# A change to a kernel

A Trainium2 kernel in raw Bass. Each change is traced through the code before it is run; then its result is given, and at the end why.

## The inputs

From the reference program:

~~~python
D_MODEL = 1024
BATCH = 1
SEQ = 256
DEPTH = 2
GRID_W = 64
CTX_LEN = 256
HEAD_DIM = 64
ROPE_THETA = 10000.0
Q_BLOCK = 128
EPS = 1e-6
A_HEADS = D_MODEL // (2 * HEAD_DIM)
A_KV_HEADS = 2
A_GROUP = A_HEADS // A_KV_HEADS
B_HEADS = D_MODEL // (4 * HEAD_DIM)
AB_SPLITS = (A_HEADS * HEAD_DIM, A_KV_HEADS * HEAD_DIM, A_KV_HEADS * HEAD_DIM,
             B_HEADS * 2 * HEAD_DIM, B_HEADS * 2 * HEAD_DIM, B_HEADS * 2 * HEAD_DIM)
AB_IN = sum(AB_SPLITS)
AB_OUT = A_HEADS * HEAD_DIM + B_HEADS * 2 * HEAD_DIM
C_HEADS = D_MODEL // HEAD_DIM
NA_ROWS = 8
NA_COLS = 16
PEER_HEADS = 8
PEER_N_KEYS = 128
PEER_N_EXPERTS = PEER_N_KEYS * PEER_N_KEYS
PEER_TOPK = 16
PEER_QDIM = 256
PEER_CHUNK = 128
kernel_name = "hybrid_diffusion_gqa_diffattn_natten_peer"
_drawn_inputs = setup_inputs
def setup_inputs(seed: int = 0) -> dict:
    key = jax.random.key(seed)
    ks = jax.random.split(key, 24)
    n_even = (DEPTH + 1) // 2
    n_odd = DEPTH // 2
    f32 = jnp.float32
    nrm = lambda k, shape, s: jax.random.normal(k, shape, f32) * s
    gain = lambda k, shape: 1.0 + 0.05 * jax.random.normal(k, shape, f32)
    return {
        "x": nrm(ks[0], (BATCH, SEQ, D_MODEL), 1.0),
        "c": nrm(ks[1], (BATCH, D_MODEL), 1.0),
        "ctx": nrm(ks[2], (BATCH, CTX_LEN, D_MODEL), 1.0),
        "c_ctx": nrm(ks[3], (D_MODEL,), 1.0),
        "ada_w": nrm(ks[4], (DEPTH, D_MODEL, 6 * D_MODEL), D_MODEL ** -0.5),
        "ada_b": nrm(ks[5], (DEPTH, 6 * D_MODEL), 0.02),
        "norm_g": gain(ks[6], (DEPTH, 2, D_MODEL)),
        "ab_w_in": nrm(ks[7], (n_even, D_MODEL, AB_IN), D_MODEL ** -0.5),
        "ab_w_out": nrm(ks[8], (n_even, AB_OUT, D_MODEL), AB_OUT ** -0.5),
        "a_q_norm": gain(ks[9], (n_even, HEAD_DIM)),
        "a_k_norm": gain(ks[10], (n_even, HEAD_DIM)),
        "b_q_norm": gain(ks[11], (n_even, HEAD_DIM)),
        "b_k_norm": gain(ks[12], (n_even, HEAD_DIM)),
        "b_lambda": nrm(ks[13], (n_even, 4, HEAD_DIM), 0.1),
        "b_subln": gain(ks[14], (n_even, 2 * HEAD_DIM)),
        "c_w_in": nrm(ks[15], (n_odd, D_MODEL, 3 * C_HEADS * HEAD_DIM), D_MODEL ** -0.5),
        "c_w_out": nrm(ks[16], (n_odd, C_HEADS * HEAD_DIM, D_MODEL), (C_HEADS * HEAD_DIM) ** -0.5),
        "c_q_norm": gain(ks[17], (n_odd, HEAD_DIM)),
        "c_k_norm": gain(ks[18], (n_odd, HEAD_DIM)),
        "c_rpb": nrm(ks[19], (n_odd, C_HEADS, 2 * NA_ROWS - 1, 2 * NA_COLS - 1), 0.2),
        "peer_w_q": nrm(ks[20], (DEPTH, D_MODEL, PEER_HEADS * PEER_QDIM), D_MODEL ** -0.5),
        "peer_keys": nrm(ks[21], (DEPTH, PEER_HEADS, 2, PEER_N_KEYS, PEER_QDIM // 2), (PEER_QDIM // 2) ** -0.5),
        "peer_u": nrm(ks[22], (DEPTH, PEER_N_EXPERTS, D_MODEL), D_MODEL ** -0.5),
        "peer_v": nrm(ks[23], (DEPTH, PEER_N_EXPERTS, D_MODEL), 0.1),
    }
def setup_inputs(seed=0):
    import zlib
    import numpy as np
    out = dict(_drawn_inputs(seed))
    spreads = {}
    factors = {'norm_g': 3.122,
     'a_q_norm': 8.0,
     'a_k_norm': 8.0,
     'b_q_norm': 8.0,
     'b_k_norm': 8.0,
     'b_lambda': 8.0,
     'b_subln': 2.734,
     'c_q_norm': 8.0,
     'c_k_norm': 8.0,
     'c_rpb': 8.0}
    for name, (base, spread) in spreads.items():
        noise = np.random.default_rng([zlib.crc32(name.encode()), seed]).standard_normal(out[name].shape)
        drawn = base * np.exp(spread * noise) if base else spread * noise
        out[name] = __import__('jax').numpy.asarray(drawn.astype(out[name].dtype))
    for name, factor in factors.items():
        out[name] = (out[name] * factor).astype(out[name].dtype)
    return out
~~~

## The kernel

This version passes the check below. Parts that the changes do not touch are left out, as marked.

~~~python
import math
from contextlib import ExitStack
import numpy as np
import concourse.bass as bass
from concourse import mybir
F32 = mybir.dt.float32
U32 = mybir.dt.uint32
ALU = mybir.AluOpType
ACT = mybir.ActivationFunctionType
AX_X = mybir.AxisListType.X
P = 128
D = 1024
KD = D // P
# ... lines 14 to 16 left out
NCH = (SEQ + CTX_LEN) // P
LAYERS = 2
HD = 64
GRID_W = 64
EPS = 1e-6
A_HEADS, A_KV, B_HEADS = 8, 2, 4
AB_IN = 2304
A_K0, A_V0, B_Q0, B_K0, B_V0 = 512, 640, 768, 1280, 1792
C_HEADS = 16
NA_COLS = 16
HEADS, NKEYS, TOPK = 8, 128, 16
# ... lines 28 to 30 left out
LOWEST = -3.0e38
# ... lines 32 to 39 stand in the diff
def constants():
# ... lines 41 to 57 left out
def take(eng, sem, n=1):
    eng.wait_ge(sem, n)
    eng.sem_inc(sem, -n)
class Chain:
    def __init__(self, eng, sem):
        self.eng, self.sem, self.n = eng, sem, 0
    def add(self, ins):
        ins.then_inc(self.sem, 1)
        self.n += 1
    def wait(self):
        self.eng.wait_ge(self.sem, self.n)
    def link(self, ins):
        self.add(ins)
        self.wait()
    def reset(self):
        self.wait()
        self.eng.sem_clear(self.sem)
        self.n = 0
def build(nc, a, out):
    ctx = ExitStack()
    with ctx:
        def sb(name, shape, dt=F32):
            return ctx.enter_context(nc.sbuf_tensor(name, shape, dt))
        def sem(name):
            return ctx.enter_context(nc.semaphore(name))
        xs = sb("xs", [P, NCH, D])
        mb = sb("mb", [P, 2, 3, D])
        grow = sb("grow", [P, D])
        h = sb("h", [P, NCH, D])
        o = h
        ring_w = sb("ring_w", [P, 2, KD, 512])
        hT = sb("hT", [P, KD, NCH * P])
        big = sb("big", [P, 17408])
        small = sb("small", [P, 5632])
        QKT0, QRY0 = 10240, 13312
        qkT = big[:, QKT0:QKT0 + 14 * 512].rearrange("p (t n) -> p t n", t=14)
# ... lines 94 to 98 left out
        kdup = small[:, 1024:2048].rearrange("p (c n) -> p c n", c=NCH)
        prob = small[:, 2048:3072].rearrange("p (s n) -> p s n", s=2)
# ... lines 101 to 107 stand in the diff
        work = small[:, 4096:4352].rearrange("p (s n) -> p s n", s=2)
        work2 = small[:, 4352:4608].rearrange("p (s n) -> p s n", s=2)
# ... lines 110 to 118 stand in the diff
        cth = small[0:16, P:2 * P]
        ident = sb("ident", [P, P])
# ... lines 121 to 124 left out
        gains = sb("gains", [P, 6, HD])
# ... lines 126 to 134 stand in the diff
        hss = sb("hss", [P, NCH * 16])
# ... lines 136 to 148 left out
        idxu = sb("idxu", [P, TURN, TOPK], U32)
        idxv = sb("idxv", [P, TURN, TOPK], U32)
# ... lines 151 to 156 left out
        ps = ctx.enter_context(nc.psum_tensor("ps", [P, 8, 512], F32))
        mod_dram = nc.dram_tensor("mod_scratch", [LAYERS, 2, 6 * D], F32, kind="Internal").ap()
        skew_dram = nc.dram_tensor("skew_scratch", [C_HEADS * NEAR, GRID_W, SKEW], F32, kind="Internal").ap()
        const_in = sem("const_in")
        c_in = sem("c_in")
# ... lines 162 to 167 stand in the diff
        pad_in = sem("pad_in")
        skew_out = sem("skew_out")
        bias_in = [sem(f"bias_in{s}") for s in range(BIAS_SLOTS)]
        keys_in = [sem(f"keys_in{n}") for n in range(LAYERS)]
        u_in = [sem(f"u_in{s}") for s in range(RING)]
        v_in = [sem(f"v_in{s}") for s in range(RING)]
        out_done = sem("out_done")
        w_free = [sem(f"w_free{s}") for s in range(2)]
        bank_free = [sem(f"bank_free{b}") for b in range(8)]
        mod01_free = sem("mod01_free")
# ... lines 178 to 183 stand in the diff
        modrow_rdy = sem("modrow_rdy")
        pad_rdy = sem("pad_rdy")
# ... lines 186 to 193 stand in the diff
        sq_rdy = sem("sq_rdy")
        ss_rdy = sem("ss_rdy")
# ... lines 196 to 229 left out
        own_v = sem("own_v")
        own_a = sem("own_a")
        own_t = sem("own_t")
        ADA_TILES = 6 * D // 512
        chunks_out = [NCH, LAT]
        groups = [n * HEADS for n in chunks_out]
# ... lines 236 to 244 stand in the diff
        def qcol(n, c, col):
# ... lines 246 to 248 left out
        def units(n):
# ... lines 250 to 266 left out
                                          last=hh % 8 == 7 and c == 1, first=hh % 8 == 0 and c == 0))
# ... lines 268 to 274 stand in the diff
        def kT(n, u):
# ... lines 276 to 287 left out
        def spread(vec, n):
            return bass.AP(tensor=vec.tensor, offset=vec.offset, ap=[[0, P], [1, n]])
        block = ctx.enter_context(nc.Block())
        @block.sync
        def _(sp):
            sp.dma_start(crow[0:8, :], a["c"].rearrange("a (k p) -> (a k) p", p=P)).then_inc(c_in, 16)
            sp.dma_start(crow[8:16, :], a["c_ctx"].rearrange("(k p) -> k p", p=P)).then_inc(c_in, 16)
            consts = [(ident, a["ident"]), (iota, a["iota"]), (win_mask, a["win_mask"]),
                      (rope_c, a["rope_c"].rearrange("(c p) n -> p c n", p=P)),
# ... lines 297 to 306 stand in the diff
            def load_ada(n, first, last):
                src = a["ada_w"][n].rearrange("(k p) m -> p k m", p=P)
# ... lines 309 to 327 stand in the diff
                    sp.dma_start(mb[:, s, slot:slot + rows, :].rearrange("p r n -> p (r n)"),
                                 spread(src, rows * D)).then_inc(done, 16)
# ... lines 330 to 345 stand in the diff
                with sp.Fori(0, 2) as i:
                    for slot in range(2):
                        load_tile(slot, wi[:, :, bass.ds(i * (2 * width) + (2 + slot) * width, width)], width)
                if n == 0:
                    take(sp, pad_rdy)
                    sp.dma_start(pad[:, 48:48 + 31], a["rpb_near"]).then_inc(pad_in, 16)
                    sp.wait_ge(pad_in, 16)
# ... lines 353 to 365 stand in the diff
                            src = bass.AP(tensor=skew_dram.tensor,
                                          offset=(hh * NEAR + 1 - odd) * GRID_W * SKEW + GRID_W - 1,
# ... lines 368 to 372 left out
                sp.dma_start(keys, a["peer_keys"][n].rearrange("h q n d -> n (h q) d")).then_inc(keys_in[n], 16)
                wq = a["peer_w_q"][n].rearrange("(k p) m -> p k m", p=P)
                with sp.Fori(0, 2) as i:
                    for slot in range(2):
                        load_tile(slot, wq[:, :, bass.ds(i * 1024 + slot * 512, 512)], 512)
# ... lines 378 to 395 stand in the diff
                if v:
# ... lines 397 to 416 stand in the diff
            own = Chain(act, own_a)
            def copy(dst, src):
                return nc.scalar.activation(dst, src, ACT.Copy)
            def tr_out(dst, width=512, shape=None):
                b = 6 + bank[0] % 2
                bank[0] += 1
                take(act, tr_rdy)
                src = ps[:, b, 0:width]
                if shape:
                    src = src.rearrange("p (t n) -> p t n", t=shape)
                copy(dst, src).then_inc(bank_free[b], 1)
            def rows_out(chunks, rdy):
# ... lines 429 to 431 left out
                act.drain().then_inc(rdy, 1)
            def sumsq(chunks):
                for c in range(chunks):
                    nc.scalar.activation(h[:, c, :], xs[:, c, :], ACT.Square, accum_out=ss[:, c:c + 1])\
                      .then_inc(ss_rdy, 1)
# ... lines 437 to 444 stand in the diff
                    act.wait_ge(x_in, 32)
                else:
# ... lines 447 to 452 stand in the diff
                    nc.scalar.activation(lam2[:], lam2[:], ACT.Exp).then_inc(lamx_rdy, 1)
                width = in_width[n]
                first = NCH if n == 0 else LAT
                for t in range(2):
                    for c in range(first):
                        take(act, proj_rdy)
                        q0 = qcol(n, c, t * width)
                        copy(big[:, q0:q0 + width], ps[:, c, 0:width]).then_inc(bank_free[c], 1)
                act.drain().then_inc(qkv_rdy, 1)
                root(hss[:, 0:first * (10 if n == 0 else 16)])
                with act.Fori(0, 2) as i:
                    for t in range(2):
                        for c in range(NCH):
                            take(act, proj_rdy)
                            q0 = qcol(n, c, (2 + t) * width)
                            copy(big[:, bass.ds(i * (2 * width) + q0, width)], ps[:, c, 0:width])\
# ... lines 469 to 474 stand in the diff
                        src = big[:, q0:q0 + 2 * HD]
                        src = bass.AP(tensor=src.tensor, offset=src.offset,
# ... lines 477 to 485 stand in the diff
                        tr_out(cT_q[:, t, :], width=256)
                    for t in range(8):
                        tr_out(cT_k[:, t, :])
                act.drain().then_inc(qkT_rdy, 1)
                us = units(n)
# ... lines 491 to 495 left out
                def pT_out(u):
                    nk = (NCH if us[u]["c"] < LAT else NCH - LAT) * P
                    take(act, tr_rdy)
                    copy(probT[:, u % 2, 0:nk], ps[:, PT_BANK, 0:nk]).then_inc(pT_rdy, 1)
                exp(0)
                for u in range(len(us)):
                    if u + 1 < len(us):
                        exp(u + 1)
# ... lines 504 to 509 stand in the diff
                root(ss[:, 0:co])
# ... lines 511 to 516 stand in the diff
                        take(act, proj_rdy)
                        copy(qryT[:, j, 0:co * P], ps[:, 2 + j, 0:co * P]).then_inc(bank_free[2 + j], 1)
                    act.drain().then_inc(qry_rdy, 1)
                    for c in range(co):
                        take(act, sc_rdy)
                        s0 = (t * co + c) * 512
                        copy(scores[:, s0:s0 + 512], ps[:, 6 + c % 2, :]).then_inc(bank_free[6 + c % 2], 1)
                    act.drain().then_inc(score_rdy, 1)
# ... lines 525 to 535 left out
                def step(g, topk=True, u=True, v=True):
                    if topk:
                        weights_exp(g + 1)
                    if v:
                        diagonals(g - LAG)
                    if u:
                        take(act, gz_rdy)
                        nc.scalar.activation(gth[:], gz[:], ACT.Tanh, scale=GELU_C).then_inc(gth_rdy, 1)
# ... lines 544 to 558 left out
        def _(pe):
# ... lines 560 to 576 left out
            def project(slot, chunks, width, done):
                for c in chunks:
                    take(pe, bank_free[c])
                    for k in range(KD):
                        mm = nc.tensor.matmul(ps[:, c, 0:width], hT[:, k, c * P:(c + 1) * P],
                                              ring_w[:, slot, k, 0:width], start=(k == 0), stop=(k == KD - 1))
                    mm.then_inc(done, 1)
                pe.drain().then_inc(w_free[slot], 1)
# ... lines 585 to 615 stand in the diff
                take(pe, hT_rdy)
                width = in_width[n]
                for slot in range(2):
                    pe.wait_ge(w_in[slot], 16 * (tiles_before(n, "in") + 1))
                    project(slot, range(NCH if n == 0 else LAT), width, proj_rdy)
                with pe.Fori(0, 2) as i:
                    for slot in range(2):
# ... lines 623 to 629 stand in the diff
                        transposes([big[:, qcol(0, c, t * P):qcol(0, c, t * P) + P] for c in range(NCH)])
# ... lines 631 to 636 stand in the diff
                else:
# ... lines 638 to 643 left out
                us = units(n)
# ... lines 645 to 658 left out
                def values(u):
# ... lines 660 to 665 left out
                    for j in range(NCH - c0):
                        v0 = qcol(n, c0 + j, q["v"])
                        mm = nc.tensor.matmul(ps[:, b0 + q["bank"], q["col"]:q["col"] + q["w"]],
                                              probT[:, u % 2, j * P:(j + 1) * P], big[:, v0:v0 + q["w"]],
                                              start=(j == 0), stop=(c0 + j == NCH - 1))
                    if q["last"]:
                        mm.then_inc(o_rdy, 1)
                for u in range(2):
                    score(u)
                for u in range(len(us)):
                    if u + 2 < len(us):
                        score(u + 2)
# ... lines 678 to 692 stand in the diff
                pe.wait_ge(own_t, n + 1)
# ... lines 694 to 699 stand in the diff
                    pe.wait_ge(w_in[slot], 16 * (tiles_before(n, "out") + 1))
                    project(slot, range(co), 512, op_rdy)
# ... lines 702 to 707 stand in the diff
                for t in range(4):
                    slot = t % 2
                    pe.wait_ge(w_in[slot], 16 * (tiles_before(n, "query") + t // 2 + 1))
                    for j in range(4):
                        take(pe, bank_free[2 + j])
                        for k in range(KD):
# ... lines 714 to 720 stand in the diff
                        for j in range(4):
                            mm = nc.tensor.matmul(ps[:, 6 + c % 2, j * P:(j + 1) * P],
                                                  qryT[:, j, c * P:(c + 1) * P], keysT[:, 4 * t + j, :],
                                                  start=True, stop=True)
                        mm.then_inc(sc_rdy, 1)
# ... lines 726 to 737 left out
                base = per * sum(groups[:n])
                turns = (groups[n] - 1 - LAG) // TURN
# ... lines 740 to 745 left out
        def _(dve):
            v = nc.vector
            own = Chain(dve, own_v)
            TT, STT, TS = v.tensor_tensor, v.scalar_tensor_tensor, v.tensor_scalar
# ... lines 750 to 787 stand in the diff
                    own.link(TT(h[:, c, :], h[:, c, :], mb[:, s, 0, :], ALU.add))
# ... lines 789 to 803 stand in the diff
                    own.link(v.tensor_reduce(hss[:, c * heads:(c + 1) * heads],
                                             tmpA[:, 0:heads * HD].rearrange("p (h n) -> p h n", n=HD), AX_X, ALU.add))
# ... lines 806 to 812 stand in the diff
                    for h0, h1, g in gain_of:
                        own.add(TT(x[:, h0:h1, :], x[:, h0:h1, :],
                                   gains[:, g, :].unsqueeze(1).to_broadcast([P, h1 - h0, HD]), ALU.mult))
                    own.wait()
                    if n == 0 and c < LAT:
# ... lines 818 to 825 left out
                        own.wait()
                        own.link(TT(x, t1, tmpB[:, 0:heads * HD].rearrange("p (h n) -> p h n", n=HD), ALU.add))
            dve.wait_ge(x_in, 32)
            for n in range(LAYERS):
# ... lines 830 to 835 stand in the diff
                    lv = lam_in.rearrange("p (a b n) -> p a b n", a=2, b=2)
                    own.link(TT(lv[:, :, 0, :], lv[:, :, 0, :], lv[:, :, 1, :], ALU.mult))
                    v.tensor_reduce(lam2[:], lv[:, :, 0, :], AX_X, ALU.add).then_inc(lam_rdy, 1)
# ... lines 839 to 845 left out
                if n == 0:
                    head_sums(0, NCH, 0, 10)
                    rms(hss[:, 0:40], hrs[:, 0:40], HD)
                    head_scale(0, NCH, 0, 10, [(0, 8, 0), (8, 10, 1)])
# ... lines 850 to 856 stand in the diff
                    dve.sem_inc(qk_rdy, 1)
                else:
# ... lines 859 to 861 left out
                    dve.sem_inc(qk_rdy, 1)
# ... lines 863 to 886 left out
                def group_out(last):
# ... lines 888 to 915 left out
                    for b in group_banks(n, q):
                        dve.sem_inc(bank_free[b], 1)
                due = []
                for u in range(len(us)):
                    row_max(u)
                    if due and u == due[0] + 3:
# ... lines 922 to 938 stand in the diff
                    rms(oss[:], ors[:], 2 * HD)
                    for c in range(NCH):
# ... lines 941 to 943 left out
                        dve.sem_inc(on_rdy, 1)
# ... lines 945 to 988 left out
                def step(g, u_from=0, select_col=None, c_u=None, c_v=None):
                    if g >= LAG - 1:
                        b = (g + 1 - LAG) % TURN
                        v.tensor_copy(idxv[:, b, :], expf[:, b, :]).then_inc(idxv_rdy, 1)
                    if select_col is not None:
                        select(select_col, (g + 1) % TURN)
                    if c_u is not None:
# ... lines 996 to 1003 stand in the diff
                                dve.sem_inc(u_free, 1)
                        own.wait()
                        dve.sem_inc(u_free, 1)
                        x = dots[:, b, :]
                        own.link(TT(gz[:], x, x, ALU.mult))
                        own.link(TS(gz[:], gz[:], 0.044715, 1.0, ALU.mult, ALU.add))
                        own.link(TT(gz[:], gz[:], x, ALU.mult))
                        dve.sem_inc(gz_rdy, 1)
                        take(dve, gexp_rdy)
                        own.link(v.reciprocal(ginv[:], gsum[:, b:b + 1]))
                        own.link(TT(gz2[:], x, gexp[:, b, :], ALU.mult))
                        own.link(TS(gz2[:], gz2[:], ginv[:, 0:1], 0.5, ALU.mult, ALU.mult))
                        take(dve, gth_rdy)
                        own.link(STT(coef[:, b, :], gth[:], 1.0, gz2[:], ALU.add, ALU.mult))
                        dve.sem_inc(coef_rdy, 1)
                    if c_v is not None:
                        take(dve, y_rdy)
                        yrow = y.rearrange("p c n -> p (c n)")[:, bass.ds(c_v * D, D)]
                        own.link(TT(yrow, ps[:, 0:2, :].rearrange("p b n -> p (b n)"), yrow, ALU.add))
                        for b in range(2):
# ... lines 1024 to 1033 stand in the diff
                select(0, 0)
# ... lines 1035 to 1037 left out
                take(dve, score_rdy, 3)
# ... lines 1039 to 1045 stand in the diff
                    if g < G + LAG - 1:
# ... lines 1047 to 1079 left out
~~~

## The check

Each version is built for the chip and then run in the instruction-level simulator with its race detector on. The run must end, and the outputs must be finite and agree with the reference within bounds. A version can fail by a data race, a semaphore race, a deadlock, NaN or inf, wrong values, a read of memory that it has not written, or a refusal by the build. The simulator fills memory that was never written with NaN and refuses most reads of bytes that still belong to an earlier tile.

## Change 1, to the kernel above

~~~diff
--- before.py
+++ after.py
@@ -32,8 +32,10 @@
 GELU_C = math.sqrt(2.0 / math.pi)
 LAG = 3
 TURN = 4
-RING = 4
+RING = 8
+RING0 = 4
 DIAGS = 8
+PARTS = 3
 BIAS_SLOTS = 4
 NEAR = 7
 SKEW = 128
@@ -101,7 +103,10 @@
         tmpB = small[:, 2048:3072]
         probT = small[:, 3072:4096].rearrange("p (s n) -> p s n", s=2)
         bias = small[:, 4096:5632].rearrange("p (s n) -> p s n", s=BIAS_SLOTS)
-        pad = small[0:C_HEADS * NEAR, 4608:4608 + SKEW]
+        pad = small[0:C_HEADS * NEAR, 4352:4352 + SKEW]
+        stage = small[0:2, 4608:5632].rearrange("p (s n) -> p s n", s=2)
+        modrow = big[0:32, 9216:9216 + PARTS * P].rearrange("p (t n) -> p t n", t=PARTS)
+        adab = big[0:32, 9216 + PARTS * P:9216 + 2 * PARTS * P].rearrange("p (t n) -> p t n", t=PARTS)
         lam_in = small[:, 4096:4096 + 4 * HD]
         keys = small[:, 0:2048].rearrange("p (t n) -> p t n", t=16)
         keysT = small[:, 2048:4096].rearrange("p (t n) -> p t n", t=16)
@@ -110,9 +115,11 @@
         cand = small[:, 4608:4864]
         cand2 = small[:, 4864:5120]
         onehot = small[:, 5120:5632]
-        uring = [mb[:, i // 2, i % 2, :] for i in range(RING)]
+        w_rows = [[ring_w[:, s, 2 * i:2 * i + 2, :].rearrange("p a b -> p (a b)") for i in range(4)]
+                  for s in range(2)]
+        uring = [mb[:, i // 2, i % 2, :] for i in range(RING0)] + w_rows[0]
         vring = [keys[:, 8 * i:8 * i + 8, :].rearrange("p t n -> p (t n)") for i in range(2)] + \
-                [big[:, 15360 + 1024 * i:15360 + 1024 * (i + 1)] for i in range(2)]
+                [big[:, 15360 + 1024 * i:15360 + 1024 * (i + 1)] for i in range(2)] + w_rows[1]
         best, expf, gexp, dots, coef = [
             grow[:, k * TURN * TOPK:(k + 1) * TURN * TOPK].rearrange("p (b n) -> p b n", n=TOPK) for k in range(5)]
         crow = small[0:16, 0:P]
@@ -126,9 +133,6 @@
         subln = sb("subln", [P, 2 * HD])
         lam2 = sb("lam2", [P, 2])
         neg_lam = sb("neg_lam", [P, 1])
-        modT = sb("modT", [P, 2, 48])
-        modrow = sb("modrow", [96, P])
-        adab = sb("adab", [96, LAYERS, P])
         cT = sb("cT", [P, 16])
         ss = sb("ss", [P, NCH])
         rstd = sb("rstd", [P, NCH])
@@ -162,6 +166,7 @@
         x_in = sem("x_in")
         adab_in = sem("adab_in")
         w_in = [sem(f"w_in{s}") for s in range(2)]
+        mod_part = [sem(f"mod_part{s}") for s in range(2)]
         mod_out = [sem(f"mod_out{n}") for n in range(LAYERS)]
         mod01_in = [[sem(f"mod01_in{n}_{k}") for k in range(2)] for n in range(LAYERS)]
         mod2_in = [[sem(f"mod2_in{n}_{k}") for k in range(2)] for n in range(LAYERS)]
@@ -178,6 +183,7 @@
         mod2_free = sem("mod2_free")
         bias_free = sem("bias_free")
         keys_free = sem("keys_free")
+        w_rows_free = [sem(f"w_rows_free{s}") for s in range(2)]
         u_free = sem("u_free")
         v_free = sem("v_free")
         diag_free = sem("diag_free")
@@ -186,8 +192,8 @@
         silu_rdy = sem("silu_rdy")
         cs_rdy = sem("cs_rdy")
         cT_rdy = sem("cT_rdy")
+        crT_rdy = sem("crT_rdy")
         ada_rdy = sem("ada_rdy")
-        modT_rdy = sem("modT_rdy")
         lam_rdy = sem("lam_rdy")
         lamx_rdy = sem("lamx_rdy")
         sq_in = sem("sq_in")
@@ -236,9 +242,10 @@
         win = [a["ab_w_in"], a["c_w_in"]]
         wout = [a["ab_w_out"], a["c_w_out"]]
         in_width = [384, 512]
-        ADA_LOOP = [ADA_TILES, ADA_TILES // 2]
-        ADA_BANK = [1, 3]
-        W_BEFORE = {(0, "ada"): 0, (0, "in"): 6, (1, "ada"): 9, (0, "out"): 15, (0, "query"): 16,
+        ADA_BANK = (4, 5)
+        ADA_GAPS = {"a": (0, 2), "b": (2, 8), "out": (8, 10), "norm2": (10, 12)}
+        W_BEFORE = {(0, "ada"): 0, (0, "in"): 6, (1, "ada a"): 9, (1, "ada b"): 10, (1, "ada out"): 13,
+                    (0, "out"): 14, (1, "ada norm2"): 15, (0, "query"): 16,
                     (1, "in"): 18, (1, "out"): 21, (1, "query"): 22}
         def tiles_before(n, stage):
             return W_BEFORE[n, stage]
@@ -268,7 +275,13 @@
             return found
         S_BANK = (4, 5, 7)
         PT_BANK = 6
-        ADA_SHARE = (ADA_TILES - ADA_LOOP[1]) * 4 * KD // (NCH * A_HEADS)
+        def u_landed(s, n, g, k):
+            before = sum((LAG * TOPK // RING0 if s < RING0 else 0) + (G - LAG) * TOPK // RING for G in groups[:n])
+            if g < LAG:
+                return before + g * TOPK // RING0 + k // RING0 + 1
+            return before + (LAG * TOPK // RING0 if s < RING0 else 0) + (g - LAG) * TOPK // RING + k // RING + 1
+        def u_slot(g, k):
+            return k % RING0 if g < LAG else (k + RING0) % RING
         def group_banks(n, u):
             b0 = 2 * (u["group"] % 2)
             return (b0,) if n == 0 and u["w"] == HD else (b0, b0 + 1)
@@ -297,10 +310,11 @@
                       (rope_s, a["rope_s"].rearrange("(c p) n -> p c n", p=P))]
             for dst, src in consts:
                 sp.dma_start(dst[:], src).then_inc(const_in, 16)
-            for n in range(LAYERS):
-                for st in range(2):
-                    sp.dma_start(adab[48 * st:48 * st + 48, n, :], a["ada_b"][n].rearrange("(j p) -> j p", p=P))\
+            def load_adab(n):
+                for s in range(2):
+                    sp.dma_start(adab[16 * s:16 * s + 16, :, :], a["ada_b"][n].rearrange("(t j p) -> j t p", t=PARTS, p=P))\
                       .then_inc(adab_in, 16)
+            load_adab(0)
             def load_tile(slot, src, width):
                 take(sp, w_free[slot])
                 sp.dma_start(ring_w[:, slot, :, 0:width], src).then_inc(w_in[slot], 16)
@@ -309,19 +323,22 @@
                 with sp.Fori(first // 2, last // 2) as i:
                     for slot in range(2):
                         load_tile(slot, src[:, :, bass.ds(i * 1024 + slot * 512, 512)], 512)
+            load_ada(0, 0, 2)
             sp.dma_start(xs[:, 0:LAT, :], a["x"][0].rearrange("(c p) n -> p c n", p=P)).then_inc(x_in, 16)
             sp.dma_start(xs[:, LAT:NCH, :], a["ctx"][0].rearrange("(c p) n -> p c n", p=P)).then_inc(x_in, 16)
-            load_ada(0, 0, ADA_TILES)
+            load_ada(0, 2, 6)
             small_in = [(gains[:, k, :], a[name][0]) for k, name in enumerate(
                 ["a_q_norm", "a_k_norm", "b_q_norm", "b_k_norm", "c_q_norm", "c_k_norm"])]
             for dst, src in small_in:
                 sp.dma_start(dst, spread(src, HD)).then_inc(const_in, 16)
             sp.dma_start(subln[:], spread(a["b_subln"], 2 * HD)).then_inc(const_in, 16)
             sp.dma_start(lam_in, spread(a["b_lambda"], 4 * HD)).then_inc(const_in, 16)
-            def mod_to_dram(n):
+            def mod_to_dram(n, part):
                 take(sp, modrow_rdy)
-                sp.dma_start(mod_dram[n].rearrange("s (j p) -> (s j) p", p=P), modrow[:]).then_inc(mod_out[n], 16)
-                sp.wait_ge(mod_out[n], 16)
+                for s in range(2):
+                    sp.dma_start(mod_dram[n, s, part * 2 * D:(part + 1) * 2 * D].rearrange("(j p) -> j p", p=P),
+                                 modrow[16 * s:16 * s + 16, part, :]).then_inc(mod_out[n], 16)
+                sp.wait_ge(mod_out[n], 32 * (part + 1))
             def load_mod(n, first, rows, slot, done):
                 for s in range(2):
                     src = mod_dram[n, s, first * D:(first + rows) * D]
@@ -330,16 +347,23 @@
             for n in range(LAYERS):
                 wi = win[n][0].rearrange("(k p) m -> p k m", p=P)
                 width = in_width[n]
-                for slot in range(2):
-                    load_tile(slot, wi[:, :, slot * width:(slot + 1) * width], width)
-                if n == 0:
-                    sp.dma_start(grow[:], spread(a["norm_g"][n, 0], D)).then_inc(mod01_in[n][0], 16)
-                    mod_to_dram(0)
-                else:
+                if n == 1:
+                    for slot in range(2):
+                        load_tile(slot, wi[:, :, slot * width:(slot + 1) * width], width)
                     take(sp, layer_done)
-                    sp.dma_start(grow[:], spread(a["norm_g"][n, 0], D)).then_inc(mod01_in[n][0], 16)
+                sp.dma_start(grow[:], spread(a["norm_g"][n, 0], D)).then_inc(mod01_in[n][0], 16)
+                if n == 0:
+                    mod_to_dram(0, 0)
                 load_mod(n, 0, 2, 0, mod01_in[n][0])
+                if n == 0:
+                    load_ada(0, 6, ADA_TILES)
+                    for slot in range(2):
+                        load_tile(slot, wi[:, :, slot * width:(slot + 1) * width], width)
+                    mod_to_dram(0, 1)
                 load_mod(n, 2, 1, 2, mod2_in[n][0])
+                if n == 0:
+                    mod_to_dram(0, 2)
+                    load_adab(1)
                 take(sp, mod01_free)
                 sp.dma_start(grow[:], spread(a["norm_g"][n, 1], D)).then_inc(mod01_in[n][1], 16)
                 load_mod(n, 3, 2, 0, mod01_in[n][1])
@@ -353,13 +377,15 @@
                     sp.dma_start(skew_dram, bass.AP(tensor=pad.tensor, offset=pad.offset,
                                                     ap=[list(pad.ap[0]), [0, GRID_W], [1, SKEW]]))\
                       .then_inc(skew_out, 16)
-                    load_ada(1, 0, ADA_TILES)
+                    load_ada(1, 0, ADA_GAPS["out"][1])
+                    mod_to_dram(1, 0)
+                    mod_to_dram(1, 1)
                 wo = wout[n][0].rearrange("(k p) m -> p k m", p=P)
                 for slot in range(2):
                     load_tile(slot, wo[:, :, slot * 512:(slot + 1) * 512], 512)
                 if n == 0:
-                    mod_to_dram(1)
-                if n == 1:
+                    load_ada(1, *ADA_GAPS["norm2"])
+                else:
                     for hh in range(C_HEADS):
                         take(sp, bias_free)
                         for odd in range(2):
@@ -378,18 +404,16 @@
                 take(sp, mod2_free)
                 load_mod(n, 5, 1, 2, mod2_in[n][1])
                 if n == 0:
+                    mod_to_dram(1, 2)
                     sp.wait_ge(skew_out, 16)
             take(sp, x_out_rdy)
             sp.dma_start(out[0].rearrange("(c p) n -> p c n", p=P), xs[:, 0:LAT, :]).then_inc(out_done, 16)
             sp.wait_ge(out_done, 16)
         @block.gpsimd
         def _(pool):
-            pool.sem_inc(u_free, RING)
-            pool.sem_inc(v_free, RING)
-            def gather(table, idx, ring, k, room, landed):
+            def gather(table, idx, row, room, landed):
                 take(pool, room)
-                pool.indirect_dma_start(ring[k % RING], None, table,
-                                        bass.IndirectOffsetOnAxis(idx[:, k:k + 1], 0)).then_inc(landed[k % RING], 16)
+                pool.indirect_dma_start(row, None, table, bass.IndirectOffsetOnAxis(idx, 0)).then_inc(landed, 16)
             def step(n, g, u=True, v=True):
                 if u:
                     take(pool, idxu_rdy)
@@ -397,20 +421,32 @@
                     take(pool, idxv_rdy)
                 for k in range(TOPK):
                     if u:
-                        gather(a[f"peer_u{n}"], idxu[:, g % TURN, :], uring, k, u_free, u_in)
+                        s = u_slot(g, k)
+                        gather(a[f"peer_u{n}"], idxu[:, g % TURN, k:k + 1], uring[s], u_free, u_in[s])
                     if v:
-                        gather(a[f"peer_v{n}"], idxv[:, (g - LAG) % TURN, :], vring, k, v_free, v_in)
+                        s = k % RING
+                        gather(a[f"peer_v{n}"], idxv[:, (g - LAG) % TURN, k:k + 1], vring[s], v_free, v_in[s])
             for n in range(LAYERS):
                 G = groups[n]
                 take(pool, peer_go)
+                pool.sem_inc(u_free, RING0)
                 for g in range(LAG):
                     step(n, g, v=False)
+                take(pool, w_rows_free[0])
+                pool.sem_inc(u_free, RING - RING0)
+                take(pool, w_rows_free[1])
+                pool.sem_inc(v_free, RING)
                 with pool.Fori(0, (G - 1 - LAG) // TURN):
                     for j in range(TURN):
                         step(n, LAG + j)
                 step(n, G - 1)
                 for g in range(G, G + LAG):
                     step(n, g, u=False)
+                    if g == G:
+                        take(pool, u_free, RING)
+                        pool.sem_inc(w_free[0], 1)
+                take(pool, v_free, RING)
+                pool.sem_inc(w_free[1], 1)
         @block.scalar
         def _(act):
             bank = [0]
@@ -437,8 +473,27 @@
             def root(t):
                 take(act, sq_in)
                 nc.scalar.activation(t, t, ACT.Sqrt).then_inc(sq_rdy, 1)
+            def ada_out(n, t, part, turns=0):
+                slot, T = t % 2, n * ADA_TILES + t
+                if T >= 2:
+                    act.wait_ge(mod_part[slot], turns + 32 * (T // 2))
+                take(act, ada_rdy)
+                own.add(copy(stage[:, slot, :], ps[0:2, ADA_BANK[slot], :]))
+                own.wait()
+                act.sem_inc(bank_free[ADA_BANK[slot]], 1)
+                for s in range(2):
+                    p0 = 16 * s + 4 * (t % 4)
+                    act.dma_start(modrow[p0:p0 + 4, part, :], stage[s:s + 1, slot, :].rearrange("s (j p) -> s j p", p=P))\
+                       .then_inc(mod_part[slot], 16)
+            def ada_outs(gap):
+                for t in range(*ADA_GAPS[gap]):
+                    if t == 0:
+                        act.wait_ge(mod_out[0], 32 * PARTS)
+                    ada_out(1, t, t // 4)
             act.wait_ge(c_in, 32)
             nc.scalar.activation(cth[:], crow[:], ACT.Tanh, scale=0.5).then_inc(silu_rdy, 1)
+            for t in range(4):
+                ada_out(0, t, 0)
             for n in range(LAYERS):
                 co = chunks_out[n]
                 if n == 0:
@@ -447,6 +502,12 @@
                     take(act, x_rdy)
                 sumsq(NCH)
                 root(ss[:])
+                if n == 0:
+                    own.reset()
+                    with act.Fori(0, PARTS - 1) as i:
+                        for j in range(4):
+                            ada_out(0, 4 + j, i + 1, i * 64)
+                        own.reset()
                 rows_out(NCH, hT_rdy)
                 if n == 0:
                     take(act, lam_rdy)
@@ -469,6 +530,7 @@
                                 .then_inc(bank_free[c], 1)
                 act.drain().then_inc(qkv_rdy, 1)
                 if n == 0:
+                    ada_outs("a")
                     take(act, ka_rdy)
                     for c in range(NCH):
                         q0 = qcol(0, c, A_K0)
@@ -477,9 +539,13 @@
                                       ap=[list(src.ap[0]), [HD, 2], [0, 2], [1, HD]])
                         copy(kdup[:, c, :].rearrange("p (a b n) -> p a b n", a=2, b=2), src)
                     act.drain().then_inc(kdup_rdy, 1)
+                if n == 0:
+                    for t in range(6):
+                        tr_out(qkT[:, t, :])
                 root(hss[:, 0:NCH * 16])
                 if n == 0:
-                    for t in range(14):
+                    ada_outs("b")
+                    for t in range(6, 14):
                         tr_out(qkT[:, t, :])
                 else:
                     for t in range(8):
@@ -504,6 +570,7 @@
                     pT_out(u)
                 if n == 0:
                     root(oss[:])
+                    ada_outs("out")
                 rows_out(co, oT_rdy)
                 take(act, x_rdy, co)
                 sumsq(co)
@@ -511,6 +578,8 @@
                 for t in range(4):
                     tr_out(keysT[:, 4 * t:4 * t + 4, :].rearrange("p t n -> p (t n)"))
                 act.drain().then_inc(keysT_rdy, 1)
+                if n == 0:
+                    ada_outs("norm2")
                 rows_out(co, hT_rdy)
                 def query_tile(t):
                     for j in range(4):
@@ -585,31 +654,23 @@
             take(pe, cs_rdy)
             pe.wait_ge(const_in, 16 * 5)
             take(pe, bank_free[4])
-            nc.tensor.transpose(ps[:, 4, 0:16], crow[:], ident[0:16, 0:16]).then_inc(ada_rdy, 1)
+            nc.tensor.transpose(ps[:, 4, 0:16], crow[:], ident[0:16, 0:16]).then_inc(crT_rdy, 1)
             take(pe, cT_rdy)
-            def ada_product(slot, m):
-                j, k = m // KD, m % KD
-                b = ADA_BANK[slot]
-                if m == 0:
-                    take(pe, bank_free[b])
-                mm = nc.tensor.matmul(ps[:, b, 2 * j:2 * j + 2], ring_w[:, slot, k, j * P:(j + 1) * P],
-                                      cT[:, k:16:8], start=(k == 0), stop=(k == KD - 1))
-                if m == 4 * KD - 1:
-                    mm.then_inc(ada_rdy, 1)
-                    pe.drain().then_inc(w_free[slot], 1)
-            def ada_loop(n):
-                with pe.Fori(0, ADA_LOOP[n] // 2) as i:
-                    for slot in range(2):
-                        pe.wait_ge(w_in[slot], i * 16 + 16 * (tiles_before(n, "ada") + 1))
-                        for m in range(4 * KD):
-                            ada_product(slot, m)
-            def ada_rows():
-                take(pe, modT_rdy)
-                take(pe, bank_free[1])
-                nc.tensor.transpose(ps[0:96, 1, 0:P], modT[:].rearrange("p s j -> p (s j)"), ident[:])\
-                    .then_inc(ada_rdy, 1)
-            ada_loop(0)
-            ada_rows()
+            def ada_tile(slot):
+                take(pe, bank_free[ADA_BANK[slot]])
+                for k in range(KD):
+                    mm = nc.tensor.matmul(ps[0:2, ADA_BANK[slot], :], cT[:, k:16:8], ring_w[:, slot, k, :],
+                                          start=(k == 0), stop=(k == KD - 1))
+                mm.then_inc(ada_rdy, 1)
+                pe.drain().then_inc(w_free[slot], 1)
+            def ada_gap(gap):
+                for t in range(*ADA_GAPS[gap]):
+                    pe.wait_ge(w_in[t % 2], 16 * (tiles_before(1, "ada " + gap) + (t - ADA_GAPS[gap][0]) // 2 + 1))
+                    ada_tile(t % 2)
+            with pe.Fori(0, ADA_TILES // 2) as i:
+                for slot in range(2):
+                    pe.wait_ge(w_in[slot], i * 16 + 16)
+                    ada_tile(slot)
             for n in range(LAYERS):
                 co = chunks_out[n]
                 rows(h, NCH, h_rdy)
@@ -623,7 +684,7 @@
                         pe.wait_ge(w_in[slot], i * 16 + 16 * (tiles_before(n, "in") + 2))
                         project(slot, range(NCH), width, proj_rdy)
                 if n == 0:
-                    ada_loop(1)
+                    ada_gap("a")
                 take(pe, qk_rdy)
                 if n == 0:
                     for t in range(4):
@@ -631,6 +692,7 @@
                     take(pe, kdup_rdy)
                     for t in range(2):
                         transposes([kdup[:, c, t * P:(t + 1) * P] for c in range(NCH)])
+                    ada_gap("b")
                     take(pe, qk_rdy)
                     for t in range(8):
                         transposes([big[:, qcol(0, c, B_Q0 + t * P):qcol(0, c, B_Q0 + t * P) + P] for c in range(NCH)])
@@ -678,15 +740,6 @@
                     prob_T(u)
                     if u:
                         values(u - 1)
-                    if n == 0 and us[u]["w"] == HD:
-                        for m in range(u * ADA_SHARE, (u + 1) * ADA_SHARE):
-                            slot = m // (4 * KD) % 2
-                            if m % (4 * KD) == 0:
-                                pe.wait_ge(w_in[slot], 16 * (tiles_before(1, "ada") + ADA_LOOP[1] // 2
-                                                             + m // (8 * KD) + 1))
-                            ada_product(slot, m % (4 * KD))
-                        if u == NCH * A_HEADS - 1:
-                            ada_rows()
                 take(pe, pT_rdy)
                 values(len(us) - 1)
                 pe.drain().then_inc(own_t, 1)
@@ -694,6 +747,8 @@
                 for b in range(4, 8):
                     pe.sem_inc(bank_free[b], 1)
                 bank[0] = 0
+                if n == 0:
+                    ada_gap("out")
                 rows(o, co, on_rdy)
                 take(pe, oT_rdy)
                 for slot in range(2):
@@ -702,6 +757,8 @@
                 pe.wait_ge(keys_in[n], 16)
                 for t in range(4):
                     transposes([keys[:, 4 * t + j, :] for j in range(4)])
+                if n == 0:
+                    ada_gap("norm2")
                 rows(h, co, h_rdy)
                 take(pe, hT_rdy)
                 take(pe, keysT_rdy)
@@ -714,7 +771,7 @@
                             mm = nc.tensor.matmul(ps[:, 2 + j, 0:co * P], ring_w[:, slot, k, j * P:(j + 1) * P],
                                                   hT[:, k, 0:co * P], start=(k == 0), stop=(k == KD - 1))
                         mm.then_inc(proj_rdy, 1)
-                    pe.drain().then_inc(w_free[slot], 1)
+                    pe.drain().then_inc(w_free[slot] if t < 2 else w_rows_free[slot], 1)
                     take(pe, qry_rdy)
                     for c in range(co):
                         take(pe, bank_free[6 + c % 2])
@@ -750,38 +807,28 @@
             take(dve, silu_rdy)
             own.link(STT(crow, cth, 1.0, crow, ALU.add, ALU.mult))
             TS(crow, crow, 0.5, None, ALU.mult).then_inc(cs_rdy, 1)
-            take(dve, ada_rdy)
-            v.tensor_copy(cT[:], ps[:, 4, 0:16]).then_inc(cT_rdy, 1)
-            def ada_out(slot, j0):
-                take(dve, ada_rdy)
-                src = ps[:, ADA_BANK[slot], 0:8].rearrange("p (j s) -> p s j", s=2)
-                v.tensor_copy(modT[:, :, bass.ds(j0, 4)], src).then_inc(bank_free[ADA_BANK[slot]], 1)
-            def mod_rows_out(n):
-                dve.drain().then_inc(modT_rdy, 1)
-                take(dve, ada_rdy)
-                if n:
-                    dve.wait_ge(mod_out[0], 16)
-                own.link(TT(modrow[:], ps[0:96, 1, 0:P], adab[:, n, :], ALU.add))
+            take(dve, crT_rdy)
+            own.link(v.tensor_copy(cT[:], ps[:, 4, 0:16]))
+            dve.sem_inc(cT_rdy, 1)
+            dve.sem_inc(bank_free[4], 1)
+            def mod_rows_out(n, part):
+                for slot in range(2):
+                    dve.wait_ge(mod_part[slot], 32 * (n * ADA_TILES // 2 + 2 * (part + 1)))
+                dve.wait_ge(adab_in, 32 * (n + 1))
+                own.link(TT(modrow[:, part, :], modrow[:, part, :], adab[:, part, :], ALU.add))
                 dve.sem_inc(modrow_rdy, 1)
-                dve.sem_inc(bank_free[1], 1)
-            own.reset()
-            with dve.Fori(0, ADA_LOOP[0] // 2) as i:
-                for slot in range(2):
-                    ada_out(slot, i * 8 + 4 * slot)
-            dve.wait_ge(adab_in, 16 * 2 * LAYERS)
-            dve.sem_inc(bank_free[4], 1)
-            mod_rows_out(0)
+            mod_rows_out(0, 0)
             def rms(sums, result, count, wait_ready=None):
                 own.link(TS(sums, sums, 1.0 / count, EPS, ALU.mult, ALU.add))
                 dve.sem_inc(sq_in, 1)
                 take(dve, sq_rdy)
                 own.link(v.reciprocal(result, sums))
             def row_norm(n, chunks, loaded, freed):
+                take(dve, ss_rdy, chunks)
+                rms(ss[:, 0:chunks], rstd[:, 0:chunks], D)
                 dve.wait_ge(loaded, 16 * 3)
                 for s in range(2):
                     own.link(STT(mb[:, s, 1, :], mb[:, s, 1, :], 1.0, grow[:], ALU.add, ALU.mult))
-                take(dve, ss_rdy, chunks)
-                rms(ss[:, 0:chunks], rstd[:, 0:chunks], D)
                 for c in range(chunks):
                     s = 0 if c < LAT else 1
                     own.link(STT(h[:, c, :], xs[:, c, :], rstd[:, c:c + 1], mb[:, s, 1, :], ALU.mult, ALU.mult))
@@ -789,15 +836,8 @@
                     dve.sem_inc(h_rdy, 1)
                 if freed is not None:
                     dve.sem_inc(freed, 1)
-            ada_next, ada_on = [0], [False]
-            def ada_between(n):
-                t = ada_next[0]
-                if ada_on[0] and t < ADA_LOOP[1]:
-                    ada_out(t % 2, 4 * t)
-                    ada_next[0] += 1
             def head_sums(n, chunks, col, heads):
                 for c in range(chunks):
-                    ada_between(n)
                     q0 = qcol(n, c, col)
                     x = big[:, q0:q0 + heads * HD]
                     own.link(TT(tmpA[:, 0:heads * HD], x, x, ALU.mult))
@@ -806,7 +846,6 @@
             def head_scale(n, chunks, col, heads, gain_of):
                 for c in range(chunks):
                     q0 = qcol(n, c, col)
-                    ada_between(n)
                     x = big[:, q0:q0 + heads * HD].rearrange("p (h n) -> p h n", n=HD)
                     r = hrs[:, c * heads:(c + 1) * heads].unsqueeze(2).to_broadcast([P, heads, HD])
                     own.link(TT(x, x, r, ALU.mult))
@@ -830,6 +869,8 @@
                 co = chunks_out[n]
                 row_norm(n, NCH, mod01_in[n][0], mod01_free)
                 if n == 0:
+                    mod_rows_out(0, 1)
+                    mod_rows_out(0, 2)
                     own.link(v.memset(pad, 0.0))
                     dve.sem_inc(pad_rdy, 1)
                     dve.wait_ge(const_in, 16 * 13)
@@ -850,7 +891,6 @@
                     dve.sem_inc(qk_rdy, 1)
                     dve.sem_inc(ka_rdy, 1)
                     take(dve, qkv_rdy)
-                    ada_on[0] = True
                     head_sums(0, NCH, B_Q0, 16)
                     rms(hss[:], hrs[:], HD)
                     head_scale(0, NCH, B_Q0, 16, [(0, 8, 2), (8, 16, 3)])
@@ -922,17 +962,9 @@
                         group_out(due.pop(0))
                     if us[u]["last"]:
                         due.append(u)
-                    if n == 0 and us[u]["w"] == HD:
-                        if (u - 1) * ADA_SHARE // (4 * KD) > max(u - 2, 0) * ADA_SHARE // (4 * KD):
-                            t = ada_next[0]
-                            ada_out(t % 2, 4 * t)
-                            ada_next[0] += 1
-                    if n == 0 and u == NCH * A_HEADS + 1:
-                        while ada_next[0] < ADA_TILES:
-                            t = ada_next[0]
-                            ada_out(t % 2, 4 * t)
-                            ada_next[0] += 1
-                        mod_rows_out(1)
+                    if n == 0 and u == A_HEADS:
+                        mod_rows_out(1, 0)
+                        mod_rows_out(1, 1)
                 group_out(due.pop(0))
                 dve.sem_inc(keys_free, 1)
                 if n == 0:
@@ -996,8 +1028,9 @@
                         b = g % TURN
                         hrow = h[:].rearrange("p c n -> p (c n)")[:, bass.ds(c_u * D, D)]
                         for k in range(TOPK):
-                            dve.wait_ge(u_in[k % RING], u_from + 16 * (base + per * g + k // RING + 1))
-                            own.add(STT(uring[k % RING], uring[k % RING], 1.0, hrow, ALU.mult, ALU.mult,
+                            s = u_slot(g, k)
+                            dve.wait_ge(u_in[s], u_from + 16 * u_landed(s, n, g, k))
+                            own.add(STT(uring[s], uring[s], 1.0, hrow, ALU.mult, ALU.mult,
                                         accum_out=dots[:, b, k:k + 1]))
                             if k:
                                 dve.wait_ge(own_v, own.n - 1)
@@ -1024,10 +1057,10 @@
                             dve.sem_inc(bank_free[b], 1)
                     own.reset()
                 if n == 0:
+                    mod_rows_out(1, 2)
+                    dve.wait_ge(mod_out[1], 32 * PARTS)
                     dve.wait_ge(skew_out, 16)
                 G = groups[n]
-                per = TOPK // RING
-                base = per * sum(groups[:n])
                 own.link(v.memset(y[:, 0:co, :], 0.0))
                 take(dve, score_rdy)
                 dve.sem_inc(peer_go, 1)
@@ -1039,7 +1072,7 @@
                 with dve.Fori(0, (G - 1 - LAG) // TURN) as i:
                     for j in range(TURN):
                         g = LAG + j
-                        step(g, i * (16 * per * TURN), i * (256 * TURN) + (g + 1) * 256,
+                        step(g, i * (16 * TOPK // RING * TURN), i * (256 * TURN) + (g + 1) * 256,
                              (i * 2 + g // 2) % co, (i * 2 + j // 2) % co)
                 step(G - 1, 0, None, (G - 1) // 2 % co, (G - 1 - LAG) // 2 % co)
                 for g in range(G, G + LAG):
~~~

### Trace

1. Hunks in order.
- Constants: RING 8, RING0 4, PARTS 3.
- `pad` moves to small 4352; `stage` is new at small 4608:5632; `modrow` and `adab` move into big 9216:9984.
- `w_rows` makes eight 1024-wide rows of `ring_w`: slot 0 joins `uring`, slot 1 joins `vring`.
- New semaphores: `mod_part`, `w_rows_free`, `crT_rdy`.
- W_BEFORE, ADA_GAPS, `u_landed`, `u_slot`.
- SP: loads reordered, `mod_to_dram` in three parts.
- Pool: ring credits per layer.
- ACT: `ada_out` evacuates banks 4 and 5 and issues DMAs.
- PE: `ada_tile` with a 2-row output; gaps in layer 0.
- DVE: `mod_rows_out` per part, `rms` earlier in `row_norm`, new `u_in` counts.

2. Do the new places overlap live data? Layer 0 projections fill 4 × 2304 = 9216 columns of `big` and `qkT` starts at 10240, so 9216:9984 sits between them. Scores in layer 0 end at (3·4+3)·512+512 = 8192. `pad` 4352:4480 lies above `lam_in` (4096:4352) and below `stage`. `cand`, `cand2` and `onehot` share `stage`'s bytes, but DVE runs `dve.wait_ge(mod_out[1], 32 * PARTS)` before `select(0, 0)`, and that value follows every read of `stage`. `work2` over `pad` is covered by the `skew_out` wait. Lines 94–98 are left out, so other views of `big` cannot be listed.

3. Operands of the ada product. lhsT `cT[:, k:16:8]` is [128,2], rhs `ring_w[:, slot, k, :]` is [128,512], output `ps[0:2, bank, :]` is one full bank. Columns k and k+8 are c and c_ctx, so rows 0 and 1 are the two streams. `start` is set at k=0 and the bank holds one group at a time. The copy reads PSUM on ScalarE, which is legal. Tile t goes to partitions 16s+4(t%4) of part t//4, four rows of 128. The `ada_b` view "(t j p) -> j t p" has 3·16·128 = 6144 elements and the same order. The DVE add covers partitions 0:32 of both operands, same quadrant. The ACT DMA's source is [1,4,128] against a [4,128] destination: equal counts and order. Whether the builder demands equal rank is not shown, so it stays a small risk.

4. Stage reuse and `mod_part`. Each tile adds 32 on its slot. T=2 waits for 32, one tile done. In the loop, t=4 waits 64; second turn t=8 waits 64+64=128, four tiles on slot 0. Layer 1 t=0: T=12, waits 192, six tiles. t=11: T=23, waits 352 = 11 tiles. Could the two DMAs of one tile mix with the next tile's count? The Trainium skill's DMA page warns that DMAs in flight sharing a semaphore can satisfy a wait early; here the full previous value is awaited before the next copy on that slot, and the only pair in flight is awaited together. DVE part p waits 32·(6n+2(p+1)): 64 for part 0, 384 at the end, both full totals.

5. `own` on ACT in the loop: reset before it, four adds, waits 1..4, reset inside. Each turn begins at zero. The later peer lines on ACT are left out.

6. Bank 4 at the start: PE takes it for the crow transpose, DVE copies `cT` with `own.link` and then increments `bank_free[4]`; tile 0 takes that. Bank 5 needs its initial credit (left out). Afterwards ACT returns each bank after `own.wait()`. Attention's end gives credits 4..7 back before `ada_gap("out")`; query projection on banks 2..5 takes credits after the norm2 evacuation.

7. Weight counts per slot: ada 0..5, in 6..8, a 9, b 10..12, out gap 13, wout 14, norm2 15, query 16..17, in 18..20. SP issues 12 ada, 6 in, 10 ada (2+6+2), 2 out, 2 norm2, 4 query. They agree.

8. Deadlock at the start? ACT does tiles 0–3, then `root(ss[:])`, which needs DVE's `sq_in`. DVE runs `mod_rows_out(0, 0)` (tiles 0–3 only), then `rms` before `wait_ge(loaded, 16 * 3)`. SP loads tiles 4–5, whose slots PE frees after tiles 2–3, and needs `modrow_rdy` only afterwards. ACT then drains tiles 4–11. SP's later `mod_to_dram(0, 1)` and `(0, 2)` wait on DVE after `row_norm`, which does not wait on PE. The order closes.

9. Layer 0 gaps. "a": ACT waits `mod_out[0]` ≥ 96, given by SP before the remaining in tiles. "b": PE does six transposes, six ada tiles, then takes `qk_rdy`; ACT drains six, does `root(hss)`, six tiles, then eight. The root needs only DVE. At u=8 DVE needs parts 0 and 1, both from gaps a and b. `load_adab(1)` follows the `modrow_rdy` of part 2, after DVE's last read of the old `adab`.

10. Tail wait: DVE needs `mod_out[1]` ≥ 96; SP reaches it after query tiles 2 and 3, which need PE's projections 0 and 1. Those need ACT's first query evacuation, not DVE's peer work, so no cycle is closed. `mod2_free` precedes this on DVE; its lines are left out.

11. Ring growth. First three groups use slots 0–3 with four credits. At g=3, k=0 the slot is 4; gather index 48. Index 52 goes to slot 0 and needs 53 ≤ 8 + consumed, so consumed ≥ 45, and slot 0's last user was index 44. The free rule holds at the switch. Later reuse is every eight.

12. `u_landed`: g=2,k=15 slot 3 gives 8+3+1 = 12. g=3,k=4 slot 0 gives 12+0+1 = 13; g=3,k=0 slot 4 gives 1. A turn adds 4·2·16 = 128, matching `16 * TOPK // RING * TURN`. Last g=31,k=12 slot 0: 12+56+2 = 70; layer 1 starts from 12+58 = 70.

13. Loan of `ring_w`. PE signals `w_rows_free` after draining tiles 2 and 3, and pool takes each before granting credits. At the end pool takes 8 from `u_free` and `v_free`, meaning all rows consumed, and only then increments `w_free`, which layer 1's `load_tile` takes. The take at g == G depends on DVE step G-1, whose v rows are already issued. Credits return to zero, so layer 1's four start clean. PE's `per` and its frees are left out; v slots remain `k % RING`, so two visits per group.

14. No fault follows from the printed lines. The riskiest new access is the gather into `ring_w` rows, closed by `take(pool, w_rows_free[0])` on entry and `take(pool, u_free, RING)` before `w_free` on exit. The forecast is a pass, with residual doubt over the rank of the ACT DMA source and hidden views of `big`.

Verdict before the run: it passes the check (chance of passing: 79 in 100).

### Result

The version passed the check.

## Why change 1 passed

A near version failed with a data race:

~~~text
RaceCondition: Single-core race (core 0)
WRITE(mb) without proper synchronization with prior op WRITE(mb) which is DVE instruction #389, but this WRITE is only synchronized with DVE instructions through #388. The current op is SDMA packets on SWDGE queue 0 (qPoolDynamic) engines 0,1,2,3,4,5,6,7,8,9,10,11,12,13,14,15 (#48 on engine 0).
[cut]
~~~

From that version to this one:

~~~diff
--- before.py
+++ after.py
@@ -282,5 +282,5 @@
             return before + (LAG * TOPK // RING0 if s < RING0 else 0) + (g - LAG) * TOPK // RING + k // RING + 1
         def u_slot(g, k):
-            return k % (RING0 if g < LAG else RING)
+            return k % RING0 if g < LAG else (k + RING0) % RING
         def group_banks(n, u):
             b0 = 2 * (u["group"] % 2)
~~~

The change holds, and the easiest place to break was the switch from four to eight u rows. `u_free` is a plain count: it says how many rows DVE has finished, not which row. Pool grants `RING0` = 4 credits, then `RING - RING0` = 4 more after `take(pool, w_rows_free[0])`.

Gather index 48 (g=3, k=0) needs 49 ≤ 8 + finished, only 41 products, so it adds no wait: gather 47, issued under four credits, already needed 48 ≤ 4 + finished, which proves 44 products, indices 0 to 43. With the near version's `k % (RING0 if g < LAG else RING)` it lands on slot 0, which index 44 (g=2, k=12) used last. DVE may not have finished that `STT(uring[s], uring[s], ...)`, which writes the row in place.

The message fits: a write of `mb` by SDMA packets on the Pool queue is ordered only through DVE #388, while #389 is the earlier `mb` write. The message gives no gather indices, but index 44 is the first product past the 44 that Pool has seen finished, and the line that differs moves only gathers from index 48 on, so the pair is index 48 against index 44.

In this version `(k + RING0) % RING` sends g=3, k=0..3 to slots 4..7, the unused `w_rows[0]`. Slot 0 returns at index 52, which needs 53 ≤ 8 + finished, so 45 products, index 44 included. From there each slot recurs every eight gathers.

The rule, that a credit count protects a row only if reuse distance is at least the credits, comes from the code.

The trace in hindsight. Step 11 decided it: it located the g=3 switch, put index 48 on slot 4 and index 52 on slot 0, and found that 45 finished products cover index 44. The near version breaks exactly that count. Step 12's counts recompute: 13, 1, 128 per turn, 70, and 12 + 58 = 70 for layer 1.



Steps 2, 6, 10 and 13 rested partly on left-out lines: other views of `big`, initial bank credits, the `mod2_free` line, and PE's peer loop. The pass settles, for the build and simulator, the doubts of step 14: the ACT DMA from `stage` was accepted, and no hidden view of `big` raised an error. It does not settle the chip.

To carry over. When a ring grows midway under a counting semaphore, compute for the first gathers after the switch which earlier user of the chosen slot the credits prove finished; new credits should meet unused rows first.
